# A change to a kernel

A Trainium2 kernel in raw Bass. Each change is traced through the code before it is run; then its result is given, and at the end why.

## The inputs

From the reference program:

~~~python
D_MODEL = 1024
BATCH = 1
SEQ = 1024
DEPTH = 2
D_MIX = D_MODEL
EPS = 1e-5
ATTN_HEADS = 4
ATTN_QK_DIM = 64
ATTN_V_DIM = 2 * ATTN_QK_DIM
ATTN_WIDTH = ATTN_HEADS * ATTN_V_DIM
Q_BLOCK = 128
ROPE_THETA = 500000.0
ROT_DIM = ATTN_QK_DIM // 4
SC_WIDTH = 256
SC_CONV = 3
SSD_HEADS = 4
SSD_HEAD_DIM = 64
SSD_WIDTH = SSD_HEADS * SSD_HEAD_DIM
SSD_GROUPS = 2
SSD_STATE = 128
SSD_HEADS_PER_GROUP = SSD_HEADS // SSD_GROUPS
SSD_CONV = 3
SSD_CHUNK = 128
SSD_XBC = SSD_WIDTH + 2 * SSD_GROUPS * SSD_STATE
D_FF = 2816
FFN_CONV = 3
Q_COLS = ATTN_HEADS * 2 * ATTN_QK_DIM
K_COLS = Q_COLS
V_COLS = ATTN_WIDTH
_SEG = [Q_COLS, K_COLS, V_COLS, SC_WIDTH, SC_WIDTH, SC_WIDTH, SSD_WIDTH, SSD_XBC, SSD_HEADS, SSD_HEADS]
SPLITS = [int(v) for v in np.cumsum(_SEG)[:-1]]
IN_COLS = int(sum(_SEG))
kernel_name = "hymba_style_bidir_diffattn_shortconv_ssd"
F32 = jnp.float32
~~~

The reference program's inputs, by name, type and shape:

~~~text
x: float32 [1, 1024, 1024]
positions: int32 [1, 1024]
norm_mix_g: float32 [2, 1024]
w_in: float32 [2, 1024, 3336]
lam_q1: float32 [2, 64]
lam_k1: float32 [2, 64]
lam_q2: float32 [2, 64]
lam_k2: float32 [2, 64]
subln_g: float32 [2, 128]
sc_conv_w: float32 [2, 3, 256]
ssd_conv_w: float32 [2, 3, 768]
ssd_conv_b: float32 [2, 768]
ssd_dt_bias: float32 [2, 2, 4]
ssd_a_log: float32 [2, 2, 4]
ssd_d: float32 [2, 4]
ssd_norm_g: float32 [2, 256]
w_out: float32 [2, 1024, 1024]
norm_ffn_g: float32 [2, 1024]
w_up: float32 [2, 1024, 5632]
ffn_conv_w: float32 [2, 3, 5632]
ffn_conv_b: float32 [2, 5632]
w_down: float32 [2, 2816, 1024]
final_norm_g: float32 [1024]
~~~

## The kernel

This version passes the check below. Parts that the changes do not touch are left out, as marked.

~~~python
import math
from contextlib import ExitStack
import numpy as np
import concourse.bass as bass
from concourse import mybir
F32 = mybir.dt.float32
F32R = mybir.dt.float32r
I32 = mybir.dt.int32
ALU = mybir.AluOpType
ACT = mybir.ActivationFunctionType
AX_X = mybir.AxisListType.X
P = 128
HALF = 512
EPS = 1e-5
ROPE_THETA = 500000.0
RING = 6
RAW = 3
# ... lines 18 to 21 left out
def build(nc, x, positions, norm_mix_g, w_in, lam_q1, lam_k1, lam_q2, lam_k2, subln_g, sc_conv_w,
          ssd_conv_w, ssd_conv_b, ssd_dt_bias, ssd_a_log, ssd_d, ssd_norm_g, w_out,
          norm_ffn_g, w_up, ffn_conv_w, ffn_conv_b, w_down, final_norm_g, out):
    _, S, D = x.shape
    L = w_in.shape[0]
    KT = D // P
    TB = S // P
    DQK = lam_q1.shape[1]
    DV = subln_g.shape[1]
# ... lines 31 to 34 left out
    SCW = sc_conv_w.shape[2]
    SCT = SCW // P
    SSDW = ssd_norm_g.shape[1]
    XT = SSDW // P
    XBCT = ssd_conv_w.shape[2] // P
    NH = ssd_d.shape[1]
    FF = w_down.shape[1]
    FT = FF // P
    CH = 2
    NCH = FT // CH
# ... lines 45 to 47 left out
    COL_Z = COL_SC + 3 * SCW
    COL_XBC = COL_Z + SSDW
    COL_DT = COL_XBC + XBCT * P
    F_TILES = ([("xbc", t, COL_XBC + t * P) for t in range(XBCT)] + [("z", t, COL_Z + t * P) for t in range(XT)]
               + [(kind, t, COL_SC + n * SCW + t * P) for t in range(SCT) for kind, n in (("c", 1), ("h", 2), ("b", 0))])
    GROUPS = [("v", COL_V), ("q", COL_Q), ("k", COL_K)]
# ... lines 54 to 60 stand in the diff
    P_UP0 = P_OUT + 2 * KT
    UPN = 4 * CH
    DNN = 2 * CH
    P_BODY = P_UP0 + UPN
    P_DN = P_BODY + (NCH - 1) * (UPN + DNN)
    PANELS = P_DN + DNN
# ... lines 67 to 69 left out
    C_G1 = 8 * FT
    C_G2 = C_G1 + KT
    C_XW = C_G2 + KT
# ... lines 73 to 76 left out
    C_LAM = C_SUB + 1
# ... lines 78 to 84 stand in the diff
        def sb(name, shape, dt=F32):
            return ctx.enter_context(nc.sbuf_tensor(name, shape, dt))
        def sem(name):
            return ctx.enter_context(nc.semaphore(name))
        xT = sb("xT", [P, KT, S])
# ... lines 90 to 92 left out
        whi = [sb(f"whi{i}", [P, HALF], F32R) for i in range(RING)]
        wlo = [sb(f"wlo{i}", [P, HALF], F32R) for i in range(RING)]
        ident = sb("ident", [P, P])
        identr = sb("identr", [P, P], F32R)
        ones = sb("ones", [P, P])
# ... lines 98 to 101 left out
        prm = sb("prm", [P, L, NPRM])
        pc = sb("pc", [P, NPRM])
        cosT = sb("cosT", [P, TB, R2])
        sinT = sb("sinT", [P, TB, R2])
# ... lines 106 to 111 stand in the diff
        mix = sb("mix", [P, 2])
        ssq = sb("ssq", [P, HEADS * TB])
        base_a = (nc.sbuf_base + 63) // 64 * 64
        KB = 1024
# ... lines 116 to 123 left out
        h_at = region(base_h, 2 * KT * S * 4)
        a_at = region(base_a, 74 * KB)
# ... lines 126 to 132 stand in the diff
        q_tok = a_at("q_tok", 0, [P, TB, HEADS * DV])
        v_tok = a_at("v_tok", 16 * KB, [P, TB, HEADS * DV])
        o_tok = q_tok
        yc = a_at("yc", 48 * KB, [P, SCT, S])
# ... lines 137 to 153 left out
        DW = TB * 2 * NH
        dtb_ = [a_at(f"dt{i}", 72 * KB + i * 4 * DW, [P, TB, 2 * NH]) for i in range(8)]
        DT_EXP, DT, DT_W, DT_DEC, DT_A, DT_CUM = (dtb_[i] for i in (2, 7, 0, 1, 4, 5))
# ... lines 157 to 167 stand in the diff
        lams = a_at("lams", 10 * KB, [P, 2, L])
# ... lines 169 to 173 left out
        o_row = [a_at(f"o_row{i}", (20 + 4 * i) * KB, [P, D]) for i in range(2)]
        ps = ctx.enter_context(nc.psum_tensor("ps", [P, 8, HALF], F32))
        def pair(u):
            k = u % 4
            return ps[:, 2 * k:2 * k + 2, :].rearrange("p b n -> p (b n)")
        def pair(k):
            return ps[:, 2 * k:2 * k + 2, :].rearrange("p b n -> p (b n)")
        def half(k, h):
            return ps[:, 2 * k + h, :]
        class Count:
            def __init__(self, name, n, credit=0):
                self.sem, self.n, self.credit = ctx.enter_context(nc.semaphore(name)), n, credit
            def until(self, l, k):
                return l * self.n + k + self.credit
        s_raw = [sem(f"raw_loaded{i}") for i in range(RAW)]
        s_split = Count("panels_split", PANELS, RAW)
        s_hi = Count("panels_hi", PANELS)
        s_panel = Count("panels_used", PANELS, RING)
# ... lines 192 to 199 left out
        s_xt1 = sem("x_feature_major_stored")
# ... lines 201 to 204 left out
        s_sq = Count("squares_written", 2 * KT)
        s_acc = Count("squares_added", 2 * KT)
        s_nsum = Count("square_sums_ready", 2)
        s_ms = Count("mean_squares_ready", 2)
# ... lines 209 to 218 stand in the diff
        s_xs = Count("xbc_ready", XBCT)
# ... lines 220 to 228 stand in the diff
        s_cum = Count("cumulated", 1)
# ... lines 230 to 256 left out
        s_ge = Count("group_rows_stored", TB * len(GROUPS))
# ... lines 258 to 282 left out
        s_ot = Count("heads_transposed", HEADS)
# ... lines 284 to 289 stand in the diff
        s_sg = Count("mlp_gate_ready", FT)
# ... lines 291 to 294 left out
        s_dn = Count("down_tile_added", NCH * KT, KT)
        STEP = UPN + DNN
# ... lines 297 to 307 left out
        def hi_of(act, l, p, i=None, width=HALF):
            at = p if i is None else p + i * STEP
            loads = p // RAW + 1 if i is None else p // RAW + 1 + i * (STEP // RAW)
            act.wait_ge(s_raw[p % RAW], (l * (PANELS // RAW) + loads) * 16)
            act.wait_ge(s_panel.sem, s_panel.until(l, at - RING + 1))
            nc.scalar.activation(whi[p % RING][:, 0:width], raw[p % RAW][:, 0:width], ACT.Copy).then_inc(s_hi.sem, 1)
        def lo_of(dve, l, p, i=None, width=HALF):
            at = p if i is None else p + i * STEP
            dve.wait_ge(s_hi.sem, s_hi.until(l, at + 1))
            nc.vector.tensor_tensor(wlo[p % RING][:, 0:width], raw[p % RAW][:, 0:width],
                                    whi[p % RING][:, 0:width].bitcast(F32), ALU.subtract).then_inc(s_split.sem, 1)
# ... lines 319 to 327 stand in the diff
            return n if n < 2 else 2 + n % 2
# ... lines 329 to 336 left out
        def _(sp):
# ... lines 338 to 366 left out
            def load(l, dst, src, p, i=None, also=False):
                sp.wait_ge(s_split.sem, s_split.until(l, (p if i is None else p + i * STEP) - RAW + 1 + also))
                sp.dma_start(dst, src).then_inc(s_raw[p % RAW], 16)
            def one(ap, l):
                return ap[bass.ds(l, 1)].rearrange("l p k n -> (l p) k n")
            def dt_slot(p):
                return raw[p % RAW][:, 0:16].rearrange("p (k n) -> p k n", n=8)
            def tiles_slot(p):
                return raw[p % RAW][:, :].rearrange("p (k c) -> p k c", c=P)
# ... lines 376 to 378 left out
            def load_dn(l, q, p, chunk, i=None):
                src = w_down[bass.ds(l, 1), bass.ds(chunk * (CH * P) + (q % CH) * P, P),
# ... lines 381 to 389 stand in the diff
                for n, (_, col) in enumerate(GROUPS):
# ... lines 391 to 409 left out
                for q in range(DNN):
# ... lines 411 to 417 stand in the diff
                sp.dma_start(out[0, b * P:(b + 1) * P, :], o_row[b % 2][:, :]).then_inc(s_out[b % 2], 16)
            for i in range(2):
                sp.wait_ge(s_out[i], 16 * (TB // 2))
        N_SETUP = 16 * (L * (4 + 7 + 4 + 2 + NH) + 1)
        @block.gpsimd
        def _(pool):
# ... lines 424 to 432 left out
            for dst, src, fill, sign in ((upto, ones, 0.0, 1), (downto, ones, 0.0, -1),
# ... lines 434 to 442 stand in the diff
                c = cosT[:, b:b + 1, :].broadcast_to([P, HC, R2])
# ... lines 444 to 452 left out
                g.tensor_tensor(t1, rot[:, 0, :, :], rot[:, 1, :, :], ALU.subtract)
# ... lines 454 to 460 stand in the diff
                        rotary(l, n, rows, b)
# ... lines 462 to 466 left out
                def pool_period(hd, p):
                    if exists(hd, p + 4):
# ... lines 469 to 487 stand in the diff
            act.sem_inc(s_e.sem, s_e.credit)
# ... lines 489 to 499 left out
            a.activation(sinT[:, :, :], ang[0][:, :, :], ACT.Sin)
# ... lines 501 to 533 stand in the diff
                                 scale=col(C_XW + XBCT + n)).then_inc(s_c1.sem, 1)
# ... lines 535 to 549 left out
                for h in range(2 * XT):
                    ahead(hi_of, act, l, P_F + 2 * XBCT + h)
                    for c in (2 * h, 2 * h + 1):
                        store_states(c)
# ... lines 554 to 561 stand in the diff
# ... lines 562 to 570 left out
                    for n in slot_tiles(c):
# ... lines 572 to 577 stand in the diff
                        ahead(hi_of, act, l, P_G + KT * n + k)
# ... lines 579 to 581 left out
                    for b in range(TB):
                        if b < TB - 1:
                            act.wait_ge(s_g.sem, s_g.until(l, (TB - 1) * n + b + 1))
# ... lines 585 to 592 stand in the diff
                                 ACT.Copy).then_inc(s_ks.sem, 1)
# ... lines 594 to 644 left out
                for h in range(HEADS):
# ... lines 646 to 648 left out
                    a.activation(ahi[:, h, :], pair(h), ACT.Identity, bias=0.0, scale=col(C_SUB)).then_inc(s_yh.sem, 1)
# ... lines 650 to 658 stand in the diff
                        b, w = col(C_FB + c), col(C_FW[1] + c)
# ... lines 660 to 668 left out
                def up_chunk(chunk, p0, i=None):
                    for n in range(2 * CH):
# ... lines 671 to 678 stand in the diff
# ... lines 679 to 695 left out
                for q in range(DNN):
# ... lines 697 to 703 stand in the diff
            links = [0]
            def link(ins, value=None):
                links[0] += 1
                ins.then_inc(s_dlink, 1)
                dve.wait_ge(s_dlink, links[0])
# ... lines 709 to 715 stand in the diff
                else:
                    dve.wait_ge(s_acc.sem, s_acc.until(l, k))
# ... lines 718 to 745 stand in the diff
# ... lines 746 to 760 left out
            for l in range(L):
                at = 0
                for i, n in enumerate((4 * FT, 4 * FT, C_LAM - C_G1)):
                    link(v.tensor_copy(prm[:, l, at:at + n], ps[:, 3 * l + i, 0:n]))
# ... lines 765 to 770 stand in the diff
                link(v.tensor_scalar(a_row, a_row, -1.0, None, ALU.mult))
# ... lines 772 to 787 left out
# ... lines 788 to 802 stand in the diff
                    dve.wait_ge(s_dv.sem, s_dv.until(l, steps[0]))
                steps = [0]
                def by_block(c):
                    return pc[:, c:c + 2 * NH].unsqueeze(1).broadcast_to([P, TB, 2 * NH])
# ... lines 807 to 825 stand in the diff
# ... lines 826 to 849 left out
                for c in range(TB):
# ... lines 851 to 854 left out
                    for dr in range(2):
                        w4 = DT_W[:, c, dr * NH:(dr + 1) * NH].unsqueeze(2).broadcast_to([P, NH, DQK])
                        last = v.tensor_tensor(xw[c % 2][:, dr, :, :], x4, w4, ALU.mult)
# ... lines 858 to 863 stand in the diff
                    for n in range(1, TB - 1):
                        for dr in range(2):
# ... lines 866 to 875 left out
                            last.then_inc(s_chain.sem, 1)
                def short_conv(n):
# ... lines 878 to 884 stand in the diff
                        v.tensor_scalar(yc[:, t, :], h_tile, col(C_SW + SCT + t), None, ALU.mult).then_inc(s_sc.sem, 1)
                        for w, (dst, src) in ((t, (slice(1, S), slice(0, S - 1))),
                                              (2 * SCT + t, (slice(0, S - 1), slice(1, S)))):
                            k = 5 * t + (2 if w == t else 3)
                            dve.wait_ge(s_sc.sem, s_sc.until(l, k))
                            v.scalar_tensor_tensor(out=yc[:, t, dst], in0=h_tile[:, src], scalar=col(C_SW + w),
# ... lines 891 to 897 stand in the diff
# ... lines 898 to 1015 left out
                for n in range(KT):
                    ahead(lo_of, dve, l, P_OUT + 2 * n)
                    ahead(lo_of, dve, l, P_OUT + 2 * n + 1)
                    dve.wait_ge(s_panel.sem, s_panel.until(l, P_OUT + 2 * n + 2))
# ... lines 1020 to 1037 stand in the diff
                    v.tensor_tensor(tg[j][:, :], tg[j][:, :], tu[j][:, :], ALU.mult).then_inc(s_mm.sem, 1)
# ... lines 1039 to 1065 left out
                for h in range(2):
                    for q in range(CH):
                        ahead(lo_of, dve, l, P_DN + h * CH + q)
# ... lines 1069 to 1076 stand in the diff
            for b in range(TB):
# ... lines 1078 to 1084 stand in the diff
            t = nc.tensor
            def k_tile(outs, w_hi, w_lo, xhi, xlo, first, last):
                for h in range(2):
                    t.matmul(outs[h], w_hi, xhi[:, h * HALF:(h + 1) * HALF], start=first, stop=False)
                for h in range(2):
                    t.matmul(outs[h], w_hi, xlo[:, h * HALF:(h + 1) * HALF], start=False, stop=False)
                for h in range(2):
                    mm = t.matmul(outs[h], w_lo, xhi[:, h * HALF:(h + 1) * HALF], start=False, stop=last)
# ... lines 1093 to 1123 stand in the diff
            pe.sem_inc(s_qt.sem, s_qt.credit)
# ... lines 1125 to 1133 left out
            t.transpose(ps[:, 6, 0:TB], pos_f[:, :], ident[0:TB, 0:TB]).then_inc(s_pset, 1)
# ... lines 1135 to 1155 stand in the diff
                def pair_free(n):
                    if n == 2:
                        pe.wait_ge(s_dtp.sem, s_dtp.until(l, 1))
                    elif n == 3:
                        pe.wait_ge(s_dv.sem, s_dv.until(l, 1))
                    elif n >= 4:
                        reader, count = free[n - 2]
                        pe.wait_ge(reader.sem, reader.until(l, count))
                def mixed(first, last):
                    for u in range(first, last):
                        n, kt = MIXED + u // KT, u % KT
                        if kt == 0:
                            pair_free(n)
# ... lines 1169 to 1178 stand in the diff
                        mm.then_inc(s_dtt.sem, 1)
# ... lines 1180 to 1374 left out
                for n in range(KT):
# ... lines 1376 to 1382 stand in the diff
                    for n in range(4):
# ... lines 1384 to 1391 left out
                        for q in range(CH):
# ... lines 1393 to 1395 left out
                            if n == 3:
                                mm.then_inc(s_panel.sem, 1)
# ... lines 1398 to 1404 stand in the diff
                        pe.wait_ge(s_dn.sem, s_dn.until(l, KT * i - 4 + n + 1))
# ... lines 1406 to 1437 left out
~~~

## The check

Each version is built for the chip and then run in the instruction-level simulator with its race detector on. The run must end, and the outputs must be finite and agree with the reference within bounds. A version can fail by a data race, a semaphore race, a deadlock, NaN or inf, wrong values, a read of memory that it has not written, or a refusal by the build. The simulator fills memory that was never written with NaN and refuses most reads of bytes that still belong to an earlier tile. The race detector takes semaphore waits and drains, with what follows from them, as order. Queue order serves between TensorE's matmuls and transposes, except in the row-tile case below; on another engine it does not order a compute instruction's write after an earlier compute instruction's read, whatever the distance. It also counts as data races, when nothing orders them, two engines on one PSUM bank and 32-partition quadrant, reads included; two matmuls from different row tiles of one tiling mode into one bank and quadrant; and two Pool instructions in which different Q7 cores both read or both write the same 16 partitions, the cores being counted from each operand's start partition. A wait on an engine's compute instruction covers its earlier compute instructions. Most reads of SBUF or PSUM bytes last written under another tensor's name are refused, padding included.

## Change 1, to the kernel above

~~~diff
--- before.py
+++ after.py
@@ -54,7 +54,8 @@
     MIXED = XBCT + XT
     SLOTS = [10, 6, 6, 6, 5, 5, 5, 5]
     assert len(SLOTS) == TB and sum(SLOTS) == (len(F_TILES) - MIXED) * KT
-    P_DT = 0
+    DT_PANELS = (0, 1, 3, 4)
+    F0_PANELS = (2, 5)
     P_F = 4
     P_G = P_F + 2 * len(F_TILES)
     P_OUT = P_G + KT * len(GROUPS)
@@ -78,7 +79,8 @@
     C_A = C_LAM + 1
     C_DTB = C_A + 2 * NH
     C_D = C_DTB + 2 * NH
-    NPRM = C_D + XT
+    C_GN = C_D + XT
+    NPRM = C_GN + KT
     INV_FREQ = [float(np.float32(ROPE_THETA) ** np.float32(-2.0 * j / ROT)) for j in range(R2)]
     LAM_INIT = [0.8 - 0.6 * math.exp(-0.3 * l) for l in range(L)]
     with ExitStack() as ctx:
@@ -106,6 +108,7 @@
         small = sb("small", [P, 64])
         minus_half = sb("minus_half", [P, 32])
         rstd = sb("rstd", [P, 32])
+        rs = sb("rs", [P, 2 * TB])
         nmax = sb("nmax", [P, 2, 2])
         lsum = sb("lsum", [P, 2, 2])
         rlsum = sb("rlsum", [P, 4, 2])
@@ -126,7 +129,6 @@
         slab_a = sb("slab_a", [P, base_a - nc.sbuf_base + 74 * KB], mybir.dt.uint8)
         ahi = h_at("ahi", 0, [P, KT, S], F32R)
         alo = h_at("alo", 32 * KB, [P, KT, S], F32R)
-        xin = h_at("xin", 0, [P, TB, D])
         kst = h_at("kst", 32 * KB, [P, HC, S], F32R)
         E = h_at("E", 0, [P, 2, 2, S])
         WT = [h_at(f"WT{i}", (20 + 4 * i) * KB, [P, TB, P]) for i in range(2)]
@@ -157,11 +159,14 @@
         sqs = a_at("sqs", 40 * KB, [P, XT, S])
         acc = a_at("acc", 64 * KB, [P, S])
         sq = a_at("sq", 68 * KB, [P, S])
-        ht = [a_at(f"ht{i}", (52 + 8 * i) * KB, [P, S]) for i in range(2)]
+        sq2 = a_at("sq2", 60 * KB, [P, S])
+        rs_row = a_at("rs_row", 48 * KB, [P, S])
+        rs_row2 = a_at("rs_row2", 68 * KB, [P, S])
         mhi = a_at("mhi", 0, [P, CH, S], F32R)
         mlo = a_at("mlo", 8 * KB, [P, CH, S], F32R)
         tg = [a_at(f"tg{i}", (32 + 4 * i) * KB, [P, S]) for i in range(2)]
         tu = [a_at(f"tu{i}", (40 + 4 * i) * KB, [P, S]) for i in range(2)]
+        xin = a_at("xin", 28 * KB, [P, TB, D])
         stage = [[a_at(f"stage{l}{i}", (3 * l + i) * 512, [P, P]) for i in range(3)] for l in range(L)]
         lamv = a_at("lamv", 4 * KB, [P, 4, L, DQK])
         lamp = a_at("lamp", 8 * KB, [P, 2, L, DQK])
@@ -209,10 +214,12 @@
         s_rs = Count("rstd_ready", 2)
         s_dg = Count("rstd_diagonals_ready", 2)
         s_nb = Count("rstd_broadcast_ready", 2)
-        s_ht = Count("normed_ready", 2 * KT)
-        s_hh = Count("normed_hi_ready", 2 * KT)
-        s_hl = Count("normed_lo_ready", 2 * KT)
+        s_nr = Count("rstd_row_ready", 2)
+        s_nr2 = Count("rstd_row_moved", 1)
+        s_hh = Count("operand_hi_ready", 2 * KT)
+        s_hl = Count("operand_lo_ready", 2 * KT)
         s_pc = Count("layer_parameters_ready", 1)
+        s_fs = Count("feature_tile_scaled", XBCT + XT)
         s_c1 = Count("conv_centre_done", XBCT)
         s_c2 = Count("conv_left_done", XBCT)
         s_c3 = Count("conv_done", XBCT)
@@ -220,9 +227,10 @@
         s_z = Count("z_gate_ready", XT)
         s_sa = Count("short_conv_c_stored", SCT)
         s_sc = Count("short_conv_steps", 5 * SCT)
+        s_ss = Count("short_conv_scaled", 3 * SCT)
         s_dtp = Count("dt_feature_major_stored", 1)
         s_dtt = Count("dt_transposed", 1)
-        STEP_A = 17
+        STEP_A = 18
         DV_STEPS = STEP_A + 3
         s_dv = Count("dt_steps", DV_STEPS)
         s_da = Count("dt_exps", 3)
@@ -284,6 +292,7 @@
         s_yh = Count("outputs_hi_ready", KT)
         s_yl = Count("outputs_lo_ready", KT)
         s_res = Count("residual_added", KT)
+        s_mr = Count("mlp_tile_scaled", 2 * FT)
         s_m1 = Count("mlp_centre_done", 2 * FT)
         s_m2 = Count("mlp_left_done", 2 * FT)
         s_m3 = Count("mlp_conv_done", 2 * FT)
@@ -319,9 +328,11 @@
         def ahead(part_of, eng, l, p, i=None):
             q = p + LOOKAHEAD
             if q < PANELS:
-                part_of(eng, l, q, i)
+                part_of(eng, l, q, i, width=panel_width(q))
             else:
-                part_of(eng, l + 1, q - PANELS, None, width=16)
+                part_of(eng, l + 1, q - PANELS, None, width=panel_width(q - PANELS))
+        def panel_width(p):
+            return 16 if p in DT_PANELS else HALF
         def psum_down(n):
             return (n + 2) % 4
         def f_pair(n):
@@ -381,9 +392,16 @@
                              (q // CH) * HALF:(q // CH + 1) * HALF].rearrange("l p n -> (l p) n")
                 load(l, raw[p % RAW][:, :], src, p, i)
             with nc.sync.Fori(0, L) as l:
-                for p in range(P_F):
-                    load(l, dt_slot(p), one(w_in_t[:, :, 2 * p:2 * p + 2, COL_DT:COL_DT + 8], l), p)
+                for p in range(P_F + 2):
+                    if p in DT_PANELS:
+                        k = 2 * DT_PANELS.index(p)
+                        load(l, dt_slot(p), one(w_in_t[:, :, k:k + 2, COL_DT:COL_DT + 8], l), p)
+                    else:
+                        k = 4 * F0_PANELS.index(p)
+                        load(l, tiles_slot(p), one(w_in_t[:, :, k:k + 4, COL_XBC:COL_XBC + P], l), p)
                 for n, (_, _, col) in enumerate(F_TILES):
+                    if n == 0:
+                        continue
                     for h in range(2):
                         p = P_F + 2 * n + h
                         load(l, tiles_slot(p), one(w_in_t[:, :, 4 * h:4 * h + 4, col:col + P], l), p)
@@ -411,7 +429,9 @@
                     load_dn(l, q, P_DN + q, NCH - 1)
             for p in range(LOOKAHEAD):
                 sp.wait_ge(s_split.sem, s_split.until(L, p - RAW + 1))
-                sp.dma_start(dt_slot(p), w_in_t[0, :, 2 * p:2 * p + 2, COL_DT:COL_DT + 8]).then_inc(s_raw[p % RAW], 16)
+                src = (w_in_t[0, :, 0:2, COL_DT:COL_DT + 8] if p in DT_PANELS else
+                       w_in_t[0, :, 0:4, COL_XBC:COL_XBC + P])
+                sp.dma_start((dt_slot if p in DT_PANELS else tiles_slot)(p), src).then_inc(s_raw[p % RAW], 16)
             sp.dma_start(fg_row[:, :], final_norm_g.partition_broadcast(P)).then_inc(s_fg, 16)
             for b in range(TB):
                 sp.wait_ge(s_row, b + 1)
@@ -434,9 +454,10 @@
                                          (capf, capf, -1e30, 1), (capb, capb, -1e30, -1)):
                 g.affine_select(out=dst[:, :], in_=src[:, :], compare_op=ALU.is_ge, fill=fill, base=0,
                                 pattern=[[sign, P]], channel_multiplier=-sign).then_inc(s_const, 1)
-            def power(c_in, c_out, l, k, n):
+            def power(c_in, c_out, l, k, n, dst=None):
                 pool.wait_ge(c_in.sem, c_in.until(l, k))
-                g.tensor_tensor(rstd[:, 0:n], small[:, 0:n], minus_half[:, 0:n], ALU.pow).then_inc(c_out.sem, 1)
+                g.tensor_tensor((rstd if dst is None else dst)[:, 0:n], small[:, 0:n], minus_half[:, 0:n],
+                                ALU.pow).then_inc(c_out.sem, 1)
             def rotary(l, n, rows, b):
                 v = rows[:, b, :].rearrange("p (h d) -> p h d", d=DQK)
                 t1, t2 = v[:, :, 0:R2], v[:, :, R2:ROT]
@@ -454,7 +475,16 @@
                 g.tensor_tensor(t2, rot[:, 2, :, :], rot[:, 3, :, :], ALU.add).then_inc(s_rb.sem, 1)
             pool.wait_ge(s_aset, 3)
             with nc.gpsimd.Fori(0, L) as l:
-                power(s_ms, s_rs, l, 1, TB)
+                power(s_ms, s_rs, l, 1, TB, rs)
+                for t in range(SCT):
+                    row = rs_row2[:, :]
+                    pool.wait_ge(s_nr2.sem, s_nr2.until(l, 1))
+                    pool.wait_ge(s_sa.sem, s_sa.until(l, t + 1))
+                    g.tensor_tensor(yc[:, t, :], yc[:, t, :], row, ALU.mult).then_inc(s_ss.sem, 1)
+                    pool.wait_ge(s_ss.sem, s_ss.until(l, 3 * t + 1))
+                    g.tensor_tensor(yc[:, t, :], yc[:, t, :], row, ALU.mult).then_inc(s_ss.sem, 1)
+                    pool.wait_ge(s_sc.sem, s_sc.until(l, 5 * t + 4))
+                    g.tensor_tensor(yc[:, t, :], yc[:, t, :], row, ALU.mult).then_inc(s_ss.sem, 1)
                 power(s_yms, s_yrs, l, 1, XT * TB)
                 for n, rows in enumerate((q_tok, k_tok)):
                     for b in range(TB):
@@ -469,19 +499,20 @@
                         q_lo(hd, p + 4)
                 pipeline(nc.gpsimd, pool_period)
                 power(s_oms, s_ors, l, 1, ITS)
-                power(s_ms, s_rs, l, 2, TB)
-            power(s_ms, s_rs, L, 1, TB)
+                power(s_ms, s_rs, l, 2, TB, rs)
+            power(s_ms, s_rs, L, 1, TB, rs)
         @block.scalar
         def _(act):
             a = nc.scalar
             def square_tile(l, k):
-                if isinstance(k, int) and k % KT >= 2:
+                if k % KT >= 2:
                     act.wait_ge(s_acc.sem, s_acc.until(l, k - 1))
-                a.activation((sq, ht[0])[k % 2][:, :], xT[:, k % KT, :], ACT.Square).then_inc(s_sq.sem, 1)
-            def normed_hi(l, n):
-                for k in range(KT):
-                    act.wait_ge(s_ht.sem, s_ht.until(l, n * KT + k + 1))
-                    a.activation(ahi[:, k, :], ht[k % 2][:, :], ACT.Copy).then_inc(s_hh.sem, 1)
+                a.activation((sq, sq2)[k % 2][:, :], xT[:, k % KT, :], ACT.Square).then_inc(s_sq.sem, 1)
+            def operand_hi(k, gain):
+                a.activation(ahi[:, k, :], xT[:, k, :], ACT.Copy, scale=gain).then_inc(s_hh.sem, 1)
+            def store_rs_row(l, n, k):
+                act.wait_ge(s_nb.sem, s_nb.until(l, n + 1))
+                a.activation(rs_row[:, :], pair(k), ACT.Copy).then_inc(s_nr.sem, 1)
             def col(c):
                 return pc[:, c:c + 1]
             act.sem_inc(s_qs.sem, s_qs.credit)
@@ -501,33 +532,39 @@
             a.activation(cosT[:, :, :], ang[1][:, :, :], ACT.Sin).then_inc(s_aset, 1)
             for k in range(KT):
                 act.wait_ge(s_xt0, k + 1)
-                a.activation(xT[:, k, :], pair(k % 4), ACT.Copy).then_inc(s_xt1, 1)
+                a.activation(xT[:, k, :], pair(1 + 2 * (k % 2)), ACT.Copy).then_inc(s_xt1, 1)
                 act.wait_ge(s_xt1, k + 1)
-                square_tile(0, k)
+                operand_hi(k, prm[:, 0, C_G1 + k:C_G1 + k + 1])
             for p in range(LOOKAHEAD):
-                hi_of(act, 0, p, width=16)
+                hi_of(act, 0, p, width=panel_width(p))
             with nc.scalar.Fori(0, L) as l:
-                normed_hi(l, 0)
-                for p in range(P_F):
-                    ahead(hi_of, act, l, p)
-                act.wait_ge(s_panel.sem, s_panel.until(l, P_F))
+                for k in range(KT):
+                    square_tile(l, k)
+                    if k % 2:
+                        ahead(hi_of, act, l, k // 2)
+                ahead(hi_of, act, l, P_F)
+                ahead(hi_of, act, l, P_F + 1)
+                act.wait_ge(s_panel.sem, s_panel.until(l, P_F + 1))
                 a.activation(dtT[:, :], pair(2)[0:8, :], ACT.Copy).then_inc(s_dtp.sem, 1)
                 def silu_xbc(t):
                     act.wait_ge(s_c3.sem, s_c3.until(l, t + 1))
                     a.activation(xbc[:, t, :], cv[t % 2][:, :], ACT.Silu).then_inc(s_xs.sem, 1)
                 for n in range(XBCT):
                     p = P_F + 2 * n
-                    ahead(hi_of, act, l, p)
-                    ahead(hi_of, act, l, p + 1)
+                    if n == 0:
+                        store_rs_row(l, 0, 3)
+                    else:
+                        ahead(hi_of, act, l, p)
+                        ahead(hi_of, act, l, p + 1)
                     if n == 2:
-                        act.wait_ge(s_dv.sem, s_dv.until(l, 3))
+                        act.wait_ge(s_dv.sem, s_dv.until(l, 4))
                         a.activation(DT_EXP[:, :, :], DT_EXP[:, :, :], ACT.Exp, scale=-1.0).then_inc(s_da.sem, 1)
                     if n == 5:
                         act.wait_ge(s_dv.sem, s_dv.until(l, DV_STEPS - 1))
                         a.activation(DT_W[:, :, :], DT_W[:, :, :], ACT.Exp).then_inc(s_da.sem, 1)
                         a.activation(DT_DEC[:, :, :], ps[:, 3, DW:2 * DW].rearrange("p (t h) -> p t h", h=2 * NH),
                                      ACT.Exp).then_inc(s_da.sem, 1)
-                    act.wait_ge(s_panel.sem, s_panel.until(l, p + 2))
+                    act.wait_ge(s_fs.sem, s_fs.until(l, n + 1))
                     if n >= 2:
                         act.wait_ge(s_xs.sem, s_xs.until(l, n - 1))
                     a.activation(cv[n % 2][:, :], pair(f_pair(n)), ACT.Identity, bias=col(C_XB + n),
@@ -554,8 +591,9 @@
                         if c + 2 < TB:
                             store_tokens(c + 2)
                     if h % 2:
-                        act.wait_ge(s_panel.sem, s_panel.until(l, P_F + 2 * XBCT + h + 1))
+                        act.wait_ge(s_fs.sem, s_fs.until(l, XBCT + h // 2 + 1))
                         a.activation(ys[:, h // 2, :], pair(f_pair(XBCT + h // 2)), ACT.Silu).then_inc(s_z.sem, 1)
+                a.activation(rs_row2[:, :], rs_row[:, :], ACT.Copy).then_inc(s_nr2.sem, 1)
                 for c in range(TB):
                     if c:
                         act.wait_ge(s_y.sem, s_y.until(l, c))
@@ -572,6 +610,7 @@
                         kind, t, _ = F_TILES[n]
                         if kind == "c":
                             act.wait_ge(s_panel.sem, s_panel.until(l, P_F + 2 * n + 2))
+                            act.wait_ge(s_nr2.sem, s_nr2.until(l, 1))
                             a.activation(yc[:, t, :], pair(f_pair(n)), ACT.Copy).then_inc(s_sa.sem, 1)
                 for n, (kind, _) in enumerate(GROUPS):
                     for k in range(KT):
@@ -585,8 +624,8 @@
                         else:
                             act.wait_ge(s_panel.sem, s_panel.until(l, P_G + KT * (n + 1)))
                         dst = {"v": v_tok, "q": q_tok, "k": k_tok}[kind]
-                        a.activation(dst[:, b, :], ps[:, b, :], ACT.Copy,
-                                     scale=DQK ** -0.5 if kind == "q" else 1.0).then_inc(s_ge.sem, 1)
+                        r = rs[:, TB + b:TB + b + 1] if kind == "q" else rs[:, b:b + 1]
+                        a.activation(dst[:, b, :], ps[:, b, :], ACT.Copy, scale=r).then_inc(s_ge.sem, 1)
                 def store_stack(b):
                     act.wait_ge(s_kt.sem, s_kt.until(l, b + 1))
                     a.activation(kst[:, :, b * P:(b + 1) * P], pair(b % 4).rearrange("p (h n) -> p h n", n=P),
@@ -650,9 +689,15 @@
                 for n in range(KT):
                     ahead(hi_of, act, l, P_OUT + 2 * n)
                     ahead(hi_of, act, l, P_OUT + 2 * n + 1)
-                    act.wait_ge(s_res.sem, s_res.until(l, n + 1))
-                    square_tile(l, KT + n)
-                normed_hi(l, 1)
+                    if n < KT - 1:
+                        act.wait_ge(s_res.sem, s_res.until(l, n + 1))
+                        square_tile(l, KT + n)
+                act.wait_ge(s_panel.sem, s_panel.until(l, P_UP0))
+                for k in range(KT):
+                    if k == 2:
+                        act.wait_ge(s_res.sem, s_res.until(l, KT))
+                        square_tile(l, 2 * KT - 1)
+                    operand_hi(k, col(C_G2 + k))
                 def centre(n, tile, j, up):
                     c = up * FT + j
                     if isinstance(c, int):
@@ -671,8 +716,9 @@
                         j, up = n // 2, n % 2
                         ahead(hi_of, act, l, p0 + 2 * n, i)
                         ahead(hi_of, act, l, p0 + 2 * n + 1, i)
-                        at = p0 + 2 * n + 2 if i is None else p0 + 2 * n + 2 + i * STEP
-                        act.wait_ge(s_panel.sem, s_panel.until(l, at))
+                        if i is None and n == 0:
+                            store_rs_row(l, 1, 1)
+                        act.wait_ge(s_mr.sem, s_mr.until(l, 2 * CH * chunk + n + 1))
                         if i is not None and up == 0:
                             act.wait_ge(s_ml.sem, s_ml.until(l, (chunk - 1) * CH + j + 1))
                         centre(n, (tg, tu)[up][j], chunk * CH + j, up)
@@ -697,7 +743,9 @@
                     ahead(hi_of, act, l, P_DN + q)
                 for n in range(KT):
                     act.wait_ge(s_dn.sem, s_dn.until(l, (NCH - 1) * KT + n + 1))
-                    square_tile(l + 1, n)
+                    operand_hi(n, col(C_GN + n))
+            for k in range(KT):
+                square_tile(L, k)
         @block.vector
         def _(dve):
             v = nc.vector
@@ -709,7 +757,7 @@
             def col(c):
                 return pc[:, c:c + 1]
             def add_squares(l, k):
-                src = (sq, ht[0])[k % 2]
+                src = (sq, sq2)[k % 2]
                 dve.wait_ge(s_sq.sem, s_sq.until(l, k + 1))
                 if k % KT == 0:
                     v.tensor_copy(acc[:, :], src[:, :]).then_inc(s_acc.sem, 1)
@@ -718,28 +766,25 @@
                     v.tensor_tensor(acc[:, :], acc[:, :], src[:, :], ALU.add).then_inc(s_acc.sem, 1)
             def mean_squares(l, n):
                 dve.wait_ge(s_nsum.sem, s_nsum.until(l, n + 1))
-                v.tensor_scalar(small[:, 0:TB], ps[:, 0, 0:TB], 1.0 / D, EPS, ALU.mult, ALU.add).then_inc(s_ms.sem, 1)
-            def diagonals(l, n, c_rs, c_dg, dst, count):
+                v.tensor_scalar(small[:, 0:TB], ps[:, (6, 0)[n], 0:TB], 1.0 / D, EPS, ALU.mult,
+                                ALU.add).then_inc(s_ms.sem, 1)
+            def diagonals(l, n, c_rs, c_dg, dst, count, factor=rstd):
                 dve.wait_ge(c_rs.sem, c_rs.until(l, n + 1))
                 for b in range(count):
-                    last = v.tensor_scalar(dst(b), ident[:, :], rstd[:, b:b + 1], None, ALU.mult)
+                    last = v.tensor_scalar(dst(b), ident[:, :], factor[:, b:b + 1], None, ALU.mult)
                 last.then_inc(c_dg.sem, 1)
-            def norm(l, n, gain):
+            def norm(l, n):
                 mean_squares(l, n)
-                diagonals(l, n, s_rs, s_dg, lambda b: sq[:, b * P:(b + 1) * P], TB)
-                dve.wait_ge(s_nb.sem, s_nb.until(l, n + 1))
-                def lo(k):
-                    dve.wait_ge(s_hh.sem, s_hh.until(l, n * KT + k + 1))
-                    v.tensor_tensor(alo[:, k, :], ht[k % 2][:, :], ahi[:, k, :].bitcast(F32),
-                                    ALU.subtract).then_inc(s_hl.sem, 1)
-                for k in range(KT):
-                    if k >= 2:
-                        dve.wait_ge(s_hl.sem, s_hl.until(l, n * KT + k - 1))
-                    v.scalar_tensor_tensor(out=ht[k % 2][:, :], in0=xT[:, k, :], scalar=col(gain + k), in1=pair(1),
-                                           op0=ALU.mult, op1=ALU.mult).then_inc(s_ht.sem, 1)
-                    if k:
-                        lo(k - 1)
-                lo(KT - 1)
+                dve.wait_ge(s_rs.sem, s_rs.until(l, n + 1))
+                v.tensor_scalar(rs[:, TB:2 * TB], rs[:, 0:TB], DQK ** -0.5, None, ALU.mult)
+                diagonals(l, n, s_rs, s_dg, lambda b: sq[:, b * P:(b + 1) * P], TB, rs)
+            def operand_lo(l, k, gain):
+                dve.wait_ge(s_hh.sem, s_hh.until(l, k + 1))
+                n = k % KT
+                v.scalar_tensor_tensor(out=alo[:, n, :], in0=xT[:, n, :], scalar=gain, in1=ahi[:, n, :].bitcast(F32),
+                                       op0=ALU.mult, op1=ALU.subtract).then_inc(s_hl.sem, 1)
+            def scale_tile(k, c_out):
+                v.tensor_tensor(pair(k), pair(k), rs_row[:, :], ALU.mult).then_inc(c_out.sem, 1)
             def taps(l, dst, src, w0, w2, c_mid, c_end, k):
                 v.scalar_tensor_tensor(out=dst[:, 1:S], in0=src[:, 0:S - 1], scalar=w0, in1=dst[:, 1:S],
                                        op0=ALU.mult, op1=ALU.add).then_inc(c_mid.sem, 1)
@@ -765,6 +810,8 @@
                     at += n
                 sub = prm[:, l, C_SUB:C_SUB + 1]
                 link(v.tensor_scalar(sub, sub, 1.0 - LAM_INIT[l], None, ALU.mult))
+            for l in range(L):
+                link(v.tensor_copy(prm[:, l, C_GN:C_GN + KT], prm[:, (l + 1) % L, C_G1:C_G1 + KT]))
             dve.wait_ge(s_aset, 1)
             for l in range(L):
                 a_row = prm[:, l, C_A:C_A + 2 * NH]
@@ -788,15 +835,20 @@
             v.tensor_scalar(ang[1][:, :, :], ang[2][:, :, :], -1.0, math.pi / 2, ALU.mult,
                             ALU.add).then_inc(s_dset, 2)
             for k in range(KT):
-                add_squares(0, k)
+                operand_lo(0, k, prm[:, 0, C_G1 + k:C_G1 + k + 1])
             for p in range(LOOKAHEAD):
-                lo_of(dve, 0, p, width=16)
+                lo_of(dve, 0, p, width=panel_width(p))
             with nc.vector.Fori(0, L) as l:
+                dve.wait_ge(s_hl.sem, s_hl.until(l, KT))
                 v.tensor_copy(pc[:, :], prm[:, bass.ds(l, 1), :].rearrange("p a n -> p (a n)")).then_inc(s_pc.sem, 1)
                 dve.wait_ge(s_pc.sem, s_pc.until(l, 1))
-                norm(l, 0, C_G1)
-                for p in range(P_F):
-                    ahead(lo_of, dve, l, p)
+                for k in range(KT):
+                    add_squares(l, k)
+                    if k % 2:
+                        ahead(lo_of, dve, l, k // 2)
+                norm(l, 0)
+                ahead(lo_of, dve, l, P_F)
+                ahead(lo_of, dve, l, P_F + 1)
                 def dstep(ins):
                     steps[0] += 1
                     ins.then_inc(s_dv.sem, 1)
@@ -807,19 +859,24 @@
                 d = [t[:, :, :] for t in dtb_]
                 for n in range(XBCT):
                     p = P_F + 2 * n
-                    ahead(lo_of, dve, l, p)
-                    ahead(lo_of, dve, l, p + 1)
+                    if n == 0:
+                        dve.wait_ge(s_nr.sem, s_nr.until(l, 1))
+                    else:
+                        ahead(lo_of, dve, l, p)
+                        ahead(lo_of, dve, l, p + 1)
                     if n == 5:
                         dve.wait_ge(s_da.sem, s_da.until(l, 2))
                         dstep(v.tensor_tensor(DT_W[:, :, :], DT_W[:, :, :], d[7], ALU.mult))
                         assert steps[0] == DV_STEPS
+                    dve.wait_ge(s_panel.sem, s_panel.until(l, p + 2))
+                    scale_tile(f_pair(n), s_fs)
                     dve.wait_ge(s_c1.sem, s_c1.until(l, n + 1))
                     taps(l, cv[n % 2], pair(f_pair(n)), col(C_XW + n), col(C_XW + 2 * XBCT + n), s_c2, s_c3, n + 1)
-                    if n == 0:
+                    if n == 1:
                         dve.wait_ge(s_dtt.sem, s_dtt.until(l, 1))
                         dstep(v.tensor_tensor(dtb_[0][:, :, :], ps[:, 6, 0:DW].rearrange("p (t h) -> p t h", h=2 * NH),
-                                              by_block(C_DTB), ALU.add))
-                    if n == 1:
+                                              rs[:, 0:TB].unsqueeze(2).broadcast_to([P, TB, 2 * NH]), ALU.mult))
+                        dstep(v.tensor_tensor(dtb_[0][:, :, :], dtb_[0][:, :, :], by_block(C_DTB), ALU.add))
                         dstep(v.tensor_scalar(d[1], d[0], 0.0, None, ALU.max))
                         dstep(v.scalar_tensor_tensor(out=d[2], in0=d[0], scalar=-1.0, in1=d[0], op0=ALU.mult,
                                                      op1=ALU.max))
@@ -858,6 +915,10 @@
                     last.then_inc(s_xw.sem, 1)
                     if c % 2:
                         ahead(lo_of, dve, l, P_F + 2 * XBCT + c // 2)
+                    if c % 4 == 3:
+                        n = XBCT + c // 4
+                        dve.wait_ge(s_panel.sem, s_panel.until(l, P_F + 2 * n + 2))
+                        scale_tile(f_pair(n), s_fs)
                 def chain_states():
                     dve.wait_ge(s_st.sem, s_st.until(l, TB))
                     dve.wait_ge(s_da.sem, s_da.until(l, 3))
@@ -878,7 +939,7 @@
                     kind, t, _ = F_TILES[n]
                     h_tile = pair(f_pair(n))
                     if kind == "h":
-                        dve.wait_ge(s_sa.sem, s_sa.until(l, t + 1))
+                        dve.wait_ge(s_ss.sem, s_ss.until(l, 3 * t + 2))
                         dve.wait_ge(s_panel.sem, s_panel.until(l, P_F + 2 * n + 2))
                         v.tensor_tensor(h_tile, h_tile, yc[:, t, :], ALU.mult).then_inc(s_sc.sem, 1)
                         dve.wait_ge(s_sc.sem, s_sc.until(l, 5 * t + 1))
@@ -891,7 +952,7 @@
                                                    in1=yc[:, t, dst], op0=ALU.mult, op1=ALU.add).then_inc(s_sc.sem, 1)
                     elif kind == "b":
                         dve.wait_ge(s_panel.sem, s_panel.until(l, P_F + 2 * n + 2))
-                        dve.wait_ge(s_sc.sem, s_sc.until(l, 5 * t + 4))
+                        dve.wait_ge(s_ss.sem, s_ss.until(l, 3 * t + 3))
                         v.tensor_tensor(yc[:, t, :], pair(f_pair(n)), yc[:, t, :], ALU.mult).then_inc(s_sc.sem, 1)
                 def skip_and_gate(c):
                     cols = slice(c * P, (c + 1) * P)
@@ -1020,18 +1081,27 @@
                     v.tensor_tensor(xT[:, n, :], pair(n % 4), xT[:, n, :], ALU.add).then_inc(s_res.sem, 1)
                     if n:
                         add_squares(l, KT + n - 1)
-                add_squares(l, 2 * KT - 1)
-                norm(l, 1, C_G2)
+                for k in range(KT):
+                    if k == 2:
+                        add_squares(l, 2 * KT - 1)
+                    operand_lo(l, KT + k, col(C_G2 + k))
+                norm(l, 1)
                 def conv(n, j, up, k):
                     c = up * FT + j
                     w0, w2 = ((col(C_FW[0] + c), col(C_FW[2] + c)) if isinstance(c, int) else
                               (pc[:, bass.ds(C_FW[0] + c, 1)], pc[:, bass.ds(C_FW[2] + c, 1)]))
+                    dve.wait_ge(s_mr.sem, s_mr.until(l, k))
                     dve.wait_ge(s_m1.sem, s_m1.until(l, k))
                     taps(l, (tg, tu)[up][n // 2], pair((n + 2) % 4), w0, w2, s_m2, s_m3, k)
                 def up_chunk(chunk, p0, i=None):
                     for n in range(2 * CH):
                         ahead(lo_of, dve, l, p0 + 2 * n, i)
                         ahead(lo_of, dve, l, p0 + 2 * n + 1, i)
+                        if i is None and n == 0:
+                            dve.wait_ge(s_nr.sem, s_nr.until(l, 2))
+                        at = p0 + 2 * n + 2 if i is None else p0 + 2 * n + 2 + i * STEP
+                        dve.wait_ge(s_panel.sem, s_panel.until(l, at))
+                        scale_tile((n + 2) % 4, s_mr)
                         conv(n, chunk * CH + n // 2, n % 2, 2 * CH * chunk + n + 1)
                 def product(k, j):
                     dve.wait_ge(s_sg.sem, s_sg.until(l, k + 1))
@@ -1069,8 +1139,10 @@
                     for n in range(4 * h, 4 * h + 4):
                         add_down(NCH - 1, n, P_DN + h * CH + CH - 1)
                         if n:
-                            add_squares(l + 1, n - 1)
-                add_squares(l + 1, KT - 1)
+                            operand_lo(l + 1, n - 1, col(C_GN + n - 1))
+                operand_lo(l + 1, KT - 1, col(C_GN + KT - 1))
+            for k in range(KT):
+                add_squares(L, k)
             mean_squares(L, 0)
             dve.wait_ge(s_rs.sem, s_rs.until(L, 1))
             dve.wait_ge(s_fg, 16)
@@ -1078,7 +1150,7 @@
                 dve.wait_ge(s_fin, b + 1)
                 if b >= 2:
                     dve.wait_ge(s_out[b % 2], 16 * (b // 2))
-                v.scalar_tensor_tensor(out=o_row[b % 2][:, :], in0=pair(b % 4), scalar=rstd[:, b:b + 1],
+                v.scalar_tensor_tensor(out=o_row[b % 2][:, :], in0=pair(b % 4), scalar=rs[:, b:b + 1],
                                        in1=fg_row[:, :], op0=ALU.mult, op1=ALU.mult).then_inc(s_row, 1)
         @block.tensor
         def _(pe):
@@ -1093,31 +1165,35 @@
                 return mm
             def halves(k, rows=P):
                 return [ps[0:rows, 2 * k + h, :] for h in range(2)]
-            def k_tile_of(l, p, k, kt, i=None):
+            def k_tile_of(l, p, k, kt, i=None, gap=1):
                 h, j = kt // 4, kt % 4
-                n = (p + h) % RING
+                q = p + gap * h
+                n = q % RING
                 if j == 0:
-                    at = p + h if i is None else p + h + i * STEP
+                    at = q if i is None else q + i * STEP
                     pe.wait_ge(s_split.sem, s_split.until(l, at + 1))
                 mm = k_tile(halves(k), whi[n][:, j * P:(j + 1) * P], wlo[n][:, j * P:(j + 1) * P],
                             ahi[:, kt, :], alo[:, kt, :], kt == 0, kt == KT - 1)
                 if j == 3:
                     mm.then_inc(s_panel.sem, 1)
-            def feature_tile(l, p, k, i=None, ready=None):
+            def feature_tile(l, p, k, i=None, ready=None, between=()):
                 for kt in range(KT):
                     if ready is not None:
                         pe.wait_ge(ready[0].sem, ready[0].until(l, ready[1] + kt + 1))
+                    for at, work in between:
+                        if at == kt:
+                            work()
                     k_tile_of(l, p, k, kt, i)
             def square_sums(l, n):
                 pe.wait_ge(s_acc.sem, s_acc.until(l, n * KT + KT))
                 for b in range(TB):
-                    mm = t.matmul(ps[:, 0, b:b + 1], acc[:, b * P:(b + 1) * P], ones[:, 0:1], start=True, stop=True)
+                    mm = t.matmul(ps[:, (6, 0)[n], b:b + 1], acc[:, b * P:(b + 1) * P], ones[:, 0:1],
+                                  start=True, stop=True)
                 mm.then_inc(s_nsum.sem, 1)
-            def norm(l, n):
-                square_sums(l, n)
+            def rs_broadcast(l, n):
                 pe.wait_ge(s_dg.sem, s_dg.until(l, n + 1))
                 for b in range(TB):
-                    mm = t.matmul(pair(1)[:, b * P:(b + 1) * P], ones[:, :], sq[:, b * P:(b + 1) * P],
+                    mm = t.matmul(pair((3, 1)[n])[:, b * P:(b + 1) * P], ones[:, :], sq[:, b * P:(b + 1) * P],
                                   start=True, stop=True)
                 mm.then_inc(s_nb.sem, 1)
             pe.sem_inc(s_panel.sem, s_panel.credit)
@@ -1135,21 +1211,25 @@
             pe.wait_ge(s_dset, 3)
             pe.wait_ge(s_xin, 16)
             for k in range(KT):
-                if k >= 4:
-                    pe.wait_ge(s_xt1, k - 3)
+                if k >= 2:
+                    pe.wait_ge(s_xt1, k - 1)
                 for b in range(TB):
-                    mm = t.transpose(pair(k % 4)[:, b * P:(b + 1) * P], xin[:, b, k * P:(k + 1) * P], ident[:, :])
+                    mm = t.transpose(pair(1 + 2 * (k % 2))[:, b * P:(b + 1) * P], xin[:, b, k * P:(k + 1) * P], ident[:, :])
                 mm.then_inc(s_xt0, 1)
             with nc.tensor.Fori(0, L) as l:
-                norm(l, 0)
-                for p in range(P_F):
-                    pe.wait_ge(s_split.sem, s_split.until(l, p + 1))
-                    for j in range(2):
-                        kt = 2 * p + j
-                        pe.wait_ge(s_hl.sem, s_hl.until(l, kt + 1))
-                        mm = k_tile(halves(2, 8), whi[p % RING][:, 8 * j:8 * j + 8], wlo[p % RING][:, 8 * j:8 * j + 8],
-                                    ahi[:, kt, :], alo[:, kt, :], kt == 0, kt == KT - 1)
-                    mm.then_inc(s_panel.sem, 1)
+                pe.wait_ge(s_dn.sem, s_dn.until(l, -1))
+                for kt in range(KT):
+                    pe.wait_ge(s_hl.sem, s_hl.until(l, kt + 1))
+                    p, j = DT_PANELS[kt // 2], kt % 2
+                    if kt == KT - 1:
+                        square_sums(l, 0)
+                    if j == 0:
+                        pe.wait_ge(s_split.sem, s_split.until(l, p + 1))
+                    mm = k_tile(halves(2, 8), whi[p % RING][:, 8 * j:8 * j + 8], wlo[p % RING][:, 8 * j:8 * j + 8],
+                                ahi[:, kt, :], alo[:, kt, :], kt == 0, kt == KT - 1)
+                    if j:
+                        mm.then_inc(s_panel.sem, 1)
+                    k_tile_of(l, F0_PANELS[0], f_pair(0), kt, gap=F0_PANELS[1] - F0_PANELS[0])
                 free = [(s_c3, n + 1) for n in range(XBCT)] + [(s_z, n + 1) for n in range(XT)]
                 for i in range(SCT):
                     free += [(s_sa, i + 1), (s_sc, 5 * i + 4), (s_sc, 5 * i + 5)]
@@ -1169,10 +1249,13 @@
                         k_tile_of(l, P_F + 2 * n, f_pair(n), kt)
                 a8 = DT_A
                 for n in range(XBCT):
-                    pair_free(n)
-                    feature_tile(l, P_F + 2 * n, f_pair(n))
-                    if n == 0:
+                    if n:
+                        pair_free(n)
+                        feature_tile(l, P_F + 2 * n, f_pair(n),
+                                     between=[(2, lambda: rs_broadcast(l, 0))] if n == 1 else ())
+                    if n == 1:
                         pe.wait_ge(s_dtp.sem, s_dtp.until(l, 1))
+                        pe.wait_ge(s_nr.sem, s_nr.until(l, 1))
                         for b in range(TB):
                             mm = t.matmul(ps[:, 6, b * 8:b * 8 + 8], dtT[:, b * P:(b + 1) * P], ident[0:8, 0:8],
                                           start=True, stop=True)
@@ -1376,7 +1459,6 @@
                     if n >= 4:
                         pe.wait_ge(s_res.sem, s_res.until(l, n - 3))
                     feature_tile(l, P_OUT + 2 * n, n % 4)
-                norm(l, 1)
                 def down_half(chunk, h, p, i=None):
                     for q in range(CH):
                         pe.wait_ge(s_split.sem, s_split.until(l, p + q + 1 if i is None else p + q + 1 + i * STEP))
@@ -1398,7 +1480,11 @@
                         if n < 3:
                             mm.then_inc(s_dr.sem, 1)
                 for n in range(2 * CH):
-                    feature_tile(l, P_UP0 + 2 * n, (n + 2) % 4, ready=(s_hl, KT) if n == 0 else None)
+                    between = [[(4, lambda: square_sums(l, 1))], [(2, lambda: rs_broadcast(l, 1))]]
+                    if n == 3:
+                        pe.wait_ge(s_nr.sem, s_nr.until(l, 2))
+                    feature_tile(l, P_UP0 + 2 * n, (n + 2) % 4, ready=(s_hl, KT) if n == 0 else None,
+                                 between=between[n] if n < 2 else ())
                 with nc.tensor.Fori(0, NCH - 1) as i:
                     for n in range(2 * CH):
                         pe.wait_ge(s_m3.sem, s_m3.until(l, 2 * CH * i + n + 1))
~~~

### Trace

1. Hunks in order.
- Constants: `DT_PANELS=(0,1,3,4)`, `F0_PANELS=(2,5)`. Parameters gain `C_GN`, KT=8 columns. New `rs` is [P,16].
- Regions: `xin` goes to a+28..60 KB, `sq2` to 60..64, `rs_row` to 48..52, `rs_row2` to 68..72 (the bytes of `sq`).
- Semaphores: `s_nr`, `s_nr2`, `s_fs`, `s_ss` and `s_mr` are new; `s_ht` goes; `STEP_A` becomes 18.
- SP: feature tile 0 is loaded as panels 2 and 5.
- Pool: powers write `rs`; three multiplications per short-conv tile.
- ACT: `operand_hi`, `store_rs_row`, squares at layer start, group scale from `rs`.
- DVE: `operand_lo`, `scale_tile`, a delayed norm, an extra dt step, `C_GN` copies.
- PE: transposes on pairs 1 and 3, dt merged with tile 0, `square_sums` on bank 6 or 0, `rs_broadcast` on pair 3 or 1.

2. Panel order. PE at kt=1 releases panel 0. At kt=3 it releases panel 1, then panel 2 by `k_tile_of` with h=0. At kt=5 it releases panel 3. At kt=7 it releases 4, then q=2+3=5. The releases run 0,1,2,3,4,5, so the ring count stays true. ACT waits `until(l, P_F + 1)`, five panels, which is just after the last dt matmul. Widths are 16 for 0,1,3,4 and 512 for 2,5 in every call, tail dummies included. The order matches.

3. Can the prologue hang? DVE's `norm(l, 0)` needs `square_sums`, at kt=7, hence splits of panels 0 to 5. `LOOKAHEAD` is not printed. DVE has issued `ahead` for p=0..3 before norm, so a lookahead of 2 already yields panel 5. PE then needs panels 6 and 7 for tile 1; the calls for 4 and 5 precede the wait for `s_nr` on both ACT and DVE. `rs_broadcast` at tile 1, kt=2 waits only for `s_dg`. ACT stores the row, DVE scales tile 0. No cycle.

4. PSUM in the first half. `s_dn.until(l,-1)` is 7 at l=0, met by credit 8; at l=1 it is NCH*8+7, so down tile 6 on pair 0 has been read. Tile 7 sat on pair 1, written next by feature tile 1; by then PE has waited for `s_hl` 8, which follows ACT's wait for the last `s_dn`. Bank 6 goes square sums, DVE read, `s_dg`, broadcast on banks 6 and 7, ACT copy, `s_nr`, dt transposes, DVE read, `s_dv` 1, feature tile 3. Each handover has a wait.

5. PSUM in the second half. `square_sums` uses bank 0 while tile 0 accumulates on pair 2; the broadcast uses pair 1 while tile 1 accumulates on pair 3. Tile 2 takes pair 0 after the `s_dg` wait, which covers DVE's earlier read of bank 0. Tile 3 takes pair 1 after `s_nr` 2. The Trainium skill's PSUM page says a start flag clears written bits over one bank and its quadrants; no open group shares a bank with these matmuls. Closed.

6. Operands. Preamble ACT reads `prm` gains after `s_xt0`, behind PE's wait for `s_dset` 3, which follows DVE's parameter writes. At the layer end `operand_hi(n)` follows `s_dn`, and final down work follows all up tiles reading `ahi`. Does `pc` get overwritten early? The copy waits for `s_hl` KT, hence `s_hh` KT, after ACT's last `col(C_GN+n)`. Mid-layer, `operand_hi` waits for all out panels; k=0,1 have `s_res` 7, and k=2 adds `s_res` 8 and square 15. DVE adds square 15 at the same k, so counts meet.

7. Is `C_GN` right? Both layers' transposed parameters are copied first, then `prm[:, l, C_GN..]` takes layer (l+1)%2. Layer 0's tail uses layer 1's gain. The tail after the last layer is unused and finite. Growth is 64+32+64 bytes.

8. `rs_row` and `yc` share 48..52 KB. Could the row be lost before its last reader? The last scaling is z tile 1, signalled on `s_fs` 8; ACT waits for that, copies to `rs_row2`, and waits for `s_nr2` before storing `yc`. In the MLP the visible `tg` and `tu` end at 48 KB. ACT waits for `s_mr` before the next rewrite. `rs_row2` covers `sq`, whose broadcast read ended before ACT's `s_nb` wait. Other buffers in lines 137 to 153, and dtT, are left out; their offsets cannot be decided.

9. Short convolution. Pool multiplies c by the row twice, DVE waits `s_ss` 3t+2 and multiplies h, taps reach `s_sc` 5t+4, Pool multiplies once more, and b waits `s_ss` 3t+3. For t=1 the values are 5, 9 and 6. The factor is the square before the taps and the first power after, as b·conv(c·h) needs. Pool's in-place steps have waits and touch SBUF only. It waits on nothing later than the taps, so it does not block.

10. Scaled PSUM tiles. `scale_tile` has one PSUM and one SBUF input. Centre waits `s_fs` or `s_mr`; taps wait `s_c1` or `s_m1`. Z tiles are scaled at c=3 (n=6) and c=7 (n=7), after that chunk's `xw` was released; ACT waits 7 and 8. PE's interleaving there is not printed, but both state inputs are already out.

11. dt steps: multiply by `rs`, add bias, max, then the d[2] step is number 4; ACT waits 4 instead of 3. `STEP_A` grows by one. Token-major groups use `rs[:, b]`, with q using the column times 0.125; Pool to DVE to PE to ACT orders it by `s_nb`. `ACT.Copy` with a [P,1] scale: the skill's ScalarE page lets an ACTIVATE take scale as a per-partition pointer, with no exception for Copy.

12. Squares. `square_tile(l,1)` rewrites `sq2` with no `s_acc` wait; ACT has since waited for later DVE work (`s_mr`, `s_dn`). `acc` is rewritten after DVE saw `s_nsum`. In the tail, bank 6 is read by `mean_squares(L, 0)` and final pair 3 is written later; the final PE waits are left out, and the previous bank 0 met its conflict at pair 0, the first block.

13. Weighing. No printed line gives a certain fault. The riskiest new access is `rs_row` under `yc`, closed by ACT's `s_fs` waits and the `s_nr2` wait before the `yc` store. What remains is region overlap in unprinted lines. The forecast is a pass.

Verdict before the run: it passes the check (chance of passing: 77 in 100).

### Result

The version passed the check.

## Why change 1 passed

A near version read memory that it had not written, or went out of bounds:

~~~text
RuntimeError: Attempt to read data for sbuf tensor raw1 (id: 9) accessed memory that's partially uninitialized
~~~

From that version to this one:

~~~diff
--- before.py
+++ after.py
@@ -329,5 +329,5 @@
             q = p + LOOKAHEAD
             if q < PANELS:
-                part_of(eng, l, q, i)
+                part_of(eng, l, q, i, width=panel_width(q))
             else:
                 part_of(eng, l + 1, q - PANELS, None, width=panel_width(q - PANELS))
@@ -840,4 +840,5 @@
                 lo_of(dve, 0, p, width=panel_width(p))
             with nc.vector.Fori(0, L) as l:
+                dve.wait_ge(s_hl.sem, s_hl.until(l, KT))
                 v.tensor_copy(pc[:, :], prm[:, bass.ds(l, 1), :].rearrange("p a n -> p (a n)")).then_inc(s_pc.sem, 1)
                 dve.wait_ge(s_pc.sem, s_pc.until(l, 1))
~~~

The easiest place to break is the width of each split. Panel 4 is now a dt panel beside 0, 1 and 3, and `dt_slot` loads only 16 columns of `raw[p % RAW]`; panels 2 and 5 hold tile 0 at 512. In this version `ahead` passes `width=panel_width(q)`, so `hi_of` and `lo_of` read only what was loaded.

The near version called `part_of(eng, l, q, i)`, whose default is `HALF`. Its message names `raw1`, the slot of panels 1 and 4. `LOOKAHEAD` is unprinted. The SP tail loads an `F0_PANELS` source within `range(LOOKAHEAD)`, so it exceeds 2. At 3, panel 3 would fail first, on `raw0`, so the likely value is 4. Panel 4 is then the first taken in the loop, and 512 columns are read from a slot that has only ever received 16. The deciding rule, no read of unwritten bytes, comes from the check and the message. In the old kernel the first panel taken there was 4, a full one.

The added `dve.wait_ge(s_hl.sem, s_hl.until(l, KT))` guards another thing: DVE's last `operand_lo` reads `pc`, which the next `tensor_copy` overwrites. By the check's rule, queue order on DVE does not order that write after the read. That failure was not run.

On a chip. No chip run of this version is shown, and a pass in the simulator leaves that open.

The trace in hindsight. The forecast was right. Step 2 decided it, with widths of 16 for panels 0, 1, 3, 4 and 512 for 2 and 5 "in every call". Step 6 closed the `pc` overwrite by the `s_hl` wait. One detail of step 3 is false: ACT does not wait for `s_nr` there. Its `store_rs_row` waits for `s_nb` and raises `s_nr`, on which DVE waits; the order and the conclusion stand. Step 8 left the overlap of `rs_row` and `rs_row2` with unprinted regions open, step 10 the unprinted PE order, and step 12 the final PE waits; the pass settles these for the simulator only. Step 3 did not need the exact `LOOKAHEAD`.

To carry over. When panels of different widths are reordered in a ring, compare the loaded width with the split width at every caller, prologue, in-loop lookahead and tail, since a default width can read columns that no load wrote.
